# A change to a kernel

A Trainium2 kernel in Tile for eight cores. Each change is traced through the code before it is run; then its result is given, and at the end why.

## The inputs

From the reference program:

~~~python
D_MODEL = 1024
BATCH = 1
SEQ = 256
DEPTH = 2
D_MIX = D_MODEL
GLA_HEADS = 4
GLA_DV = 64
GLA_DK = GLA_DV // 2
GLA_GATE_RANK = 16
GLA_TAU = 16.0
GLA_CHUNK = 64
CONV_CH = D_MIX // 4
CONV_WIDTH = 31
SWA_Q_HEADS = 8
SWA_KV_HEADS = 2
SWA_HEAD_DIM = 64
SWA_WINDOW = 128
SWA_BLOCK = 128
D_FF = 2816
RMS_EPS = 1e-6
LN_EPS = 1e-5
kernel_name = "hybrid_gla_conformer_swa_macaron"
_drawn_inputs = setup_float32
def setup_float32(seed: int = 0) -> dict:
    key = jax.random.key(0)
    ks = jax.random.split(key, 16)
    f32 = jnp.float32
    d_in = sum(_in_proj_widths())
    nrm = lambda k, shape, scale: jax.random.normal(k, shape, f32) * scale
    return {
        "x": jax.random.normal(ks[0], (BATCH, SEQ, D_MODEL), f32),
        "norm_g": 1.0 + nrm(ks[1], (DEPTH, 6, D_MODEL), 0.05),
        "ffn_w_gate": nrm(ks[2], (DEPTH, 2, D_MODEL, D_FF), D_MODEL ** -0.5),
        "ffn_w_up": nrm(ks[3], (DEPTH, 2, D_MODEL, D_FF), D_MODEL ** -0.5),
        "ffn_w_down": nrm(ks[4], (DEPTH, 2, D_FF, D_MODEL), D_FF ** -0.5),
        "w_in": nrm(ks[5], (DEPTH, D_MODEL, d_in), D_MODEL ** -0.5),
        "gla_w_gate2": nrm(ks[6], (DEPTH, GLA_GATE_RANK, GLA_HEADS * GLA_DK), GLA_GATE_RANK ** -0.5),
        "gla_b_gate": nrm(ks[7], (DEPTH, GLA_HEADS * GLA_DK), 0.1),
        "gla_norm_g": 1.0 + nrm(ks[8], (DEPTH, GLA_HEADS, GLA_DV), 0.05),
        "conv_w": nrm(ks[9], (DEPTH, CONV_WIDTH, CONV_CH), CONV_WIDTH ** -0.5),
        "conv_b": nrm(ks[10], (DEPTH, CONV_CH), 0.02),
        "conv_ln_g": 1.0 + nrm(ks[11], (DEPTH, CONV_CH), 0.05),
        "conv_ln_b": nrm(ks[12], (DEPTH, CONV_CH), 0.02),
        "swa_sinks": nrm(ks[13], (DEPTH, SWA_Q_HEADS), 0.5),
        "w_out": nrm(ks[14], (DEPTH, D_MIX, D_MODEL), D_MIX ** -0.5),
    }
def setup_float32(seed=0):
    import zlib
    import numpy as np
    out = dict(_drawn_inputs(seed))
    spreads = {}
    factors = {'conv_ln_b': 4.034}
    for name, (base, spread) in spreads.items():
        noise = np.random.default_rng([zlib.crc32(name.encode()), seed]).standard_normal(out[name].shape)
        drawn = base * np.exp(spread * noise) if base else spread * noise
        out[name] = __import__('jax').numpy.asarray(drawn.astype(out[name].dtype))
    for name, factor in factors.items():
        out[name] = (out[name] * factor).astype(out[name].dtype)
    return out
def setup_inputs():
    return {k: jnp.asarray(v).astype(jnp.bfloat16) for k, v in setup_float32(0).items()}
~~~

## The kernel

This version passes the check below. Parts that the changes do not touch are left out, as marked.

~~~python
import numpy as np
import ml_dtypes
from concourse import mybir
import concourse.bass as bass
BF = mybir.dt.bfloat16
F32 = mybir.dt.float32
AF = mybir.ActivationFunctionType
OP = mybir.AluOpType
AX8 = ("core_a", "core_b", "hbm")
AX4 = ("core_a", "core_b")
G8 = [list(range(8))]
CH = [(0, 128), (128, 128), (256, 96)]
SYNC = mybir.DependencyInfo(mybir.DependencyClass.Sync, mybir.DependencyReason.DATA)
def input_shard_spec():
    return {
        "ffn_w_gate": (None, None, None, AX8),
        "ffn_w_up": (None, None, None, AX8),
        "ffn_w_down": (None, None, AX8, None),
        "gla_w_gate2": (None, None, AX4),
        "gla_b_gate": (None, AX4),
        "gla_norm_g": (None, AX4, "hbm"),
        "conv_w": (None, None, AX8),
        "conv_b": (None, AX8),
        "conv_ln_g": (None, AX8),
        "conv_ln_b": (None, AX8),
        "swa_sinks": (None, AX8),
    }
# ... lines 28 to 45 left out
    bias = np.stack([np.where(ok, (2.0 ** -(h + 1)) * dist, 1e30) for h in range(8)])
# ... lines 47 to 55 left out
class Op:
    bonus, dummy, cols, mode = 0.0, None, 0.0, None
    def __init__(self, eng, run, outs, ins, dur):
        self.eng, self.run, self.outs, self.ins, self.dur = eng, run, outs, ins, dur
def _is_ap(x):
    return hasattr(x, "tensor") and hasattr(x, "ap")
def _box(ap):
    d = ap.ap
    ps = max(d[0][0], 1)
    p0, f0 = divmod(ap.offset, ps)
    f1 = f0 + sum((n - 1) * st for st, n in d[1:]) + 1
    if "PSUM" in str(ap.space).upper() or ".PS" in str(ap.space).upper():
        return (ap.tensor.name, 0, 128, 0, 1 << 30)
    return (ap.tensor.name, p0, p0 + d[0][1], f0, f1)
def _free(ap):
    n = 1
    for _, c in ap.ap[1:]:
        n *= c
    return n
class Rec:
    def __init__(self, key, eng):
        self.key, self.e, self.idle = key, eng, None
    def __getattr__(self, name):
        fn = getattr(self.e, name)
        key = self.key
        def call(*a, **k):
# ... lines 82 to 85 left out
            if name == "tensor_tensor_reduce":
                outs.append(ins.pop())
            n = max(_free(x) for x in (outs[0], *ins)) if key != "PE" else _free(outs[0])
            fast = 1.0
            if key == "DVE":
                vs = [x for x in (*outs, *ins) if _free(x) > 1]
                flat = all(_box(x)[4] != 1 << 30 and x.ap[-1][0] == 1 for x in vs)
                half = all("16" in str(x.dtype) for x in vs)
                if flat and name in ("tensor_scalar", "tensor_copy"):
                    fast = 4.0 if half else 2.0
                elif flat and half and name == "tensor_tensor":
                    fast = 2.0
            wide = 0.05 if ins and _box(ins[0])[4] == 1 << 30 else 0.093
            dur = {"PE": max(0.028, n / 1950), "ACT": wide + n / 1200, "DVE": 0.065 + n / 960 / fast, "POOL": 0.3 + n * 0.0007}[key]
            if key == "ACT":
                dur += 0.093 * (("accum_out" in k) + any(_is_ap(k.get(x)) for x in ("scale", "bias")))
            if key == "PE" and "float32" in str(ins[0].dtype):
                dur *= 4
            op = Op(key, lambda: fn(*a, **k), [_box(x) for x in outs], [_box(x) for x in ins], dur)
            if key == "PE":
                op.cols = n * ins[0].shape[0] / 128
                up = lambda v: 32 if v <= 32 else 64 if v <= 64 else 128
                op.mode = (up(ins[0].shape[0]), up(aps[0].shape[0]), op.ins[0][1], op.outs[0][1])
            if key == "PE" and k.get("start") and len(aps[0].shape) == 2 and aps[0].shape[1] <= 128 and self.idle is not None:
                m, w = aps[0].shape
                op.fill = w
                op.dummy = lambda: fn(aps[0], lhsT=self.idle[:, 0:m], rhs=self.idle[:, 0:w], start=True, stop=True)
            return op
        return call
def urgent(g, p):
    r = None
    while True:
        try:
            it = g.send(r)
        except StopIteration as e:
            return e.value
        if isinstance(it, list):
            it[0].bonus = p
        elif hasattr(it, "eng"):
            it.bonus = p
        r = yield it
class Send:
    bonus = 0.0
    def __init__(self, run, dst, src, kind):
        self.run, self.eng, self.kind = run, "POOL", kind
        self.outs, self.ins, self.dur = [_box(dst)], [_box(src)], 0.06
class Load:
    eng, bonus, outs, ins = "SP", 0.0, (), ()
    def __init__(self, run, gap):
        self.run, self.gap = run, gap
class Sched:
    PHASE = 8.7
    LAT = {"PE": 0.2, "ACT": 0.145, "DVE": 0.13, "POOL": 0.15, "DMA": 0.0}
    def __init__(self):
        self.loads, self.last, self.busy = [], (-1.0, None), {}
        self.free = {"SP": 0.0, "PE": 0.0, "ACT": 0.0, "DVE": 0.0, "POOL": 0.0}
        self.w, self.r, self.alias = {}, {}, {}
        self.dma, self.mode = 0.0, None
    def _hits(self, table, box):
        for b, t, e in table.get(self.alias.get(box[0], box[0]), ()):
            if b[1] < box[2] and box[1] < b[2] and b[3] < box[4] and box[3] < b[4]:
                yield t, e
    def load(self, ap, dur, arrive=None):
        if arrive is None:
            self.free["SP"] += 0.45
            self.dma = max(self.dma, self.free["SP"] + 0.6) + dur
            arrive = self.dma + 0.9
        self.w.setdefault(_box(ap)[0], []).append((_box(ap), arrive, "DMA"))
    def ready(self, ops, eng):
        t = 0.0
        for op in ops:
            for b in op.ins:
                for end, e in self._hits(self.w, b):
                    if not (eng == "PE" and e == "PE"):
                        t = max(t, end + self.LAT[e])
            for b in op.outs:
                for table in (self.w, self.r):
                    for end, e in self._hits(table, b):
                        if e != eng:
                            t = max(t, end + self.LAT[e])
        return t
    def note(self, op, end, eng=None):
        eng = eng or op.eng
        for table, boxes in ((self.w, op.outs), (self.r, op.ins)):
            for b in boxes:
                q = table.setdefault(self.alias.get(b[0], b[0]), [])
                q[:] = [x for x in q if x[0] != b][-40:]
                q.append((b, end, eng))
    def start(self, item):
        ops = item if isinstance(item, list) else [item]
        e = ops[0].eng
        return max(self.ready(ops, e), self.free[e])
    def rate(self, t):
        return 1950 if self.busy.get(int((t + self.PHASE) / 3.4133) - 1, 0) >= 3060 else 1200
    def count(self, t, cols):
        k = int((t + self.PHASE) / 3.4133)
        self.busy[k] = self.busy.get(k, 0) + cols
    def emit(self, item, t):
        ops = item if isinstance(item, list) else [item]
        if ops[0].eng == "PE" and ops[0].dummy is not None:
            w, f = ops[0].fill, self.free["PE"] + 0.1
            while True:
                d = max(0.028, w / self.rate(f))
                if f + d > t - 0.25 - 0.1 * (t - self.free["PE"]):
                    break
                ops[0].dummy()
                self.count(f, w)
                f += d
        for op in ops:
            if isinstance(op, Send):
                self.free["POOL"] = t + op.dur
                go = t + 0.45
                d = 0.73 if op.kind else 0.37
                while self.loads and self.loads[0] <= go:
                    self.dma = max(self.dma, self.loads.pop(0)) + 0.55
                go = max(go, self.dma)
                op.run()
                self.dma = go + d
                self.note(op, go + d + 0.35, "DMA")
                res = None
            elif isinstance(op, Load):
                ap = op.run(self.last)
                if ap is not None:
                    self.loads.append(t + 1.3)
                    self.load(ap, 0, max(self.dma, t + 1.3) + 1.5)
                self.free["SP"] = t + op.gap
                res = None
            else:
                d = op.dur
                if op.eng == "PE":
                    if self.rate(t) < 1900:
                        d *= 1.62
                    if op.mode != self.mode:
                        d += 0.1
                        self.mode = op.mode
                    self.count(t, op.cols)
                t += d
                self.free[op.eng] = t
                res = op.run()
                if t > self.last[0]:
                    self.last = (t, res)
                self.note(op, t)
        return res
    def go(self, gens):
        live = [dict(g=g, item=None, kids=None, par=None, pr=i) for i, g in enumerate(gens)]
        for x in list(live):
            self.step(x, None, live)
        while live:
            best = None
            for x in live:
                if callable(x["item"]) and x["item"]():
                    self.step(x, None, live)
                    best = 0
                    break
                if x["item"] is None or callable(x["item"]):
                    continue
                st = self.start(x["item"])
                it = x["item"]
                k = (st - (it[0] if isinstance(it, list) else it).bonus, x["pr"])
                if best is None or k < best[0]:
                    best = (k, x)
            if best == 0:
                continue
            assert best is not None, "stuck"
            x = best[1]
            st = self.start(x["item"])
            self.step(x, self.emit(x["item"], st), live)
    def step(self, x, res, live):
        try:
            it = x["g"].send(res)
        except StopIteration:
            live.remove(x)
            p = x["par"]
            if p is not None:
                p["kids"] -= 1
                if p["kids"] == 0:
# ... lines 262 to 276 left out
def kernel(tc, ins, outs):
    nc = tc.nc
    V, A, P, T, S = nc.vector, nc.scalar, nc.gpsimd, nc.tensor, nc.sync
# ... lines 280 to 284 left out
    with (
        tc.sbuf_pool(name="wts", bufs=1) as wp,
        tc.sbuf_pool(name="tmp", bufs=2) as tp,
        tc.psum_pool(name="ps", bufs=1) as pp,
    ):
        turn = [0]
        def ps(shape, name):
            turn[0] += 1
            return pp.tile(shape, F32, name=name, tag=f"b{turn[0] % 2}{turn[0] // 2 % 4}", bufs=1)
        def tmp(shape, dt, name, bufs=2):
            return tp.tile(shape, dt, name=name, tag=name, bufs=bufs)
        sch = Sched()
        V_, A_, P_, T_ = Rec("DVE", V), Rec("ACT", A), Rec("POOL", P), Rec("PE", T)
        def ld(o, i, dur):
            S.dma_start(out=o, in_=i)
            sch.load(o, dur)
        A.preload_act_table_set("natural_log_exp_and_others")
        pid = S.partition_id()
        xn = [tp.tile([128, 1024], BF, name=f"xn{h}", tag=("xna", "xb2")[h], bufs=1) for h in range(2)]
        ld(xn[0][:], x_d[0, 0:128, :], 0.76)
        first = wp.tile([128, 192], BF, name="first")
        ld(first[:], first_d[:, :], 0.14)
        ld(xn[1][:], x_d[0, 128:256, :], 0.76)
        ident, eye4, selc = first[:, 0:128], first[:, 128:160], first[0:32, 160:192]
        ng = wp.tile([96, 128], BF, name="ng")
        A.dma_start(out=ng[:], in_=ins["norm_g"].rearrange("l i (c p) -> (l i c) p", p=128))
        wg, wu, wd, wd2 = {}, {}, {}, {}
        loads = {}
        def ffn_tiles(f):
            wg[f] = wp.tile([128, 8, 352], BF, name=f"wg{f}")
            wu[f] = wp.tile([128, 8, 352], BF, name=f"wu{f}")
            wd[f] = wp.tile([128, 2, 1024], BF, name=f"wd{f}")
            wd2[f] = wp.tile([96, 1024], BF, name=f"we{f}")
        def ffn_loads(f):
# ... lines 319 to 323 left out
            for k in range(0, 8, 2):
                r.append((wg[f][:, k:k + 2, :], gd[:, k:k + 2, :]))
                r.append((wu[f][:, k:k + 2, :], ud[:, k:k + 2, :]))
            for c in range(2):
                r.append((wd[f][:, c, :], dd[128 * c:128 * c + 128, :]))
            r.append((wd2[f][:], dd[256:352, :]))
            return r
        for f in range(2):
            ffn_tiles(f)
# ... lines 333 to 335 left out
        for n, (o, i) in enumerate(ffn_loads(0)):
            ld(o, i, 0.55 if n < 8 else 0.75)
        xo = wp.tile([32, 1024], BF, name="xo")
        for h in range(2):
            ld(xo[16 * h:16 * h + 16, :], x_d[0, bass.ds(pid * 16 + 128 * h, 16), :], 0.1)
        wm, wr, wn, wo = [], [], [], []
        for l in range(2):
            wm.append(wp.tile([128, 8, 176], BF, name=f"wm{l}"))
            wr.append(wp.tile([128, 8, 4, 4, 32], BF, name=f"wr{l}"))
            wn.append(wp.tile([128, 8, 160], BF, name=f"wn{l}"))
            wo.append(wp.tile([128, 1024], BF, name=f"wo{l}"))
        def mix_loads(l):
            wi = ins["w_in"][l].rearrange("(k p) f -> p k f", p=128)
            h, q = pid // 2, pid // 4
            seg = lambda off, n: wi[:, :, bass.ds(off, n)]
            r = [
                (wm[l][:, :, 160:176], wi[:, :, 768:784]),
                (wm[l][:, :, 128:160], seg(pid * 32 + 512, 32)),
                (wr[l][:, :, 1, 0, :], seg(pid * 32 + 1040, 32)),
                (wr[l][:, :, 0, 0, :], seg(pid * 32 + 784, 32)),
                (wr[l][:, :, 2, 0, :], seg(h * 32 + 128, 32)),
                (wr[l][:, :, 3, 0, :], seg(h * 32, 32)),
                (wm[l][:, :, 0:64], seg(pid * 64 + 1296, 64)),
                (wm[l][:, :, 64:128], seg(q * 64 + 1808, 64)),
                (wn[l][:, :, 0:64], seg(q * 64 + 1936, 64)),
                (wn[l][:, :, 64:96], seg(pid * 32 + 256, 32)),
                (wn[l][:, :, 96:128], seg(h * 128 + 288 - pid * 32, 32)),
            ]
            wod = ins["w_out"][l]
            r.append((wo[l][0:32, :], wod[bass.ds(pid * 32, 32), :]))
            r.append((wo[l][32:64, :], wod[bass.ds(pid * 32 + 256, 32), :]))
            r.append((wo[l][64:128, :], wod[bass.ds(pid * 64 + 512, 64), :]))
            return r
        def mix_fix(l, P=P):
            r = []
            for j in (1, 0, 2, 3):
                r.append(P.tensor_copy(wr[l][:, :, j, 1:4, :], wr[l][:, :, j, 0:1, :].broadcast_to([128, 8, 3, 32])))
            r.append(P.tensor_copy(wn[l][:, :, 128:160], wr[l][:, :, 2, 0, :]))
            return r
        cst = wp.tile([128, 1792], BF, name="cst")
        tk, tqb, tsuf, cmask = cst[:, 0:1024], cst[:, 1024:1280], cst[:, 1280:1408], cst[:, 1408:1536]
        grp, off = cst[:, 1536:1664], cst[:, 1664:1792]
        swb = wp.tile([128, 256], BF, name="swb")
        cw = wp.tile([32, 2, 32], BF, name="cw")
        V.memset(cw[:], 0.0)
        P.dma_start(out=cw[0:31, :, :], in_=ins["conv_w"].rearrange("l w c -> w l c"))
        pvb = wp.tile([64, 8], BF, name="pvb")
        P.dma_start(out=pvb[0:32, 0:2], in_=ins["gla_norm_g"].rearrange("l a p -> p (l a)"))
        P.dma_start(out=pvb[32:64, 2:4], in_=ins["conv_b"].rearrange("l p -> p l"))
        P.dma_start(out=pvb[32:64, 4:6], in_=ins["conv_ln_g"].rearrange("l p -> p l"))
        P.dma_start(out=pvb[32:64, 6:8], in_=ins["conv_ln_b"].rearrange("l p -> p l"))
        snb = wp.tile([128, 2], BF, name="snb")
        P.dma_start(out=snb[:], in_=ins["swa_sinks"].rearrange("l a -> (l a)").partition_broadcast(128))
        g2 = wp.tile([128, 2, 32], BF, name="g2")
        P.dma_start(out=g2[32:48, :, :], in_=ins["gla_w_gate2"].rearrange("l k f -> k l f"))
        P.dma_start(out=g2[48:49, :, :], in_=ins["gla_b_gate"].rearrange("l f -> (l f)").rearrange("(a l f) -> a l f", a=1, l=2))
        ld(swb[:], bias_d[bass.ds(pid, 1)].rearrange("a p f -> (a p) f"), 0.2)
        ld(cst[:], cst_d[:, :], 1.4)
        ones = wp.tile([128, 128], BF, name="ones")
        V.memset(ones[:], 1.0 / 1024)
        one1 = wp.tile([128, 32], BF, name="one1")
        V.memset(one1[:], 1.0)
        o64 = wp.tile([64, 32], BF, name="o64")
        V.memset(o64[:], 1.0 / 64)
        onf = wp.tile([128, 32], F32, name="onf")
        V.memset(onf[:], 1.0 / 4096)
        eps6 = wp.tile([128, 1], F32, name="eps6")
        V.memset(eps6[:], 1e-6)
        eps5 = wp.tile([128, 1], F32, name="eps5")
        V.memset(eps5[:], 1e-5)
        gl = []
        for h in range(2):
            gl.append(wp.tile([128, 128], BF, name=f"gl{h}"))
            P.memset(gl[h][32:64, :], 1.0)
        U = []
        for l in range(2):
            U.append(wp.tile([128, 288], BF, name=f"U{l}"))
            P.memset(U[l][:], 0.0)
        gn = wp.tile([128, 12, 8], F32, name="gn")
        xr = [wp.tile([128, 8, 16], F32, name=f"xr{h}") for h in range(2)]
        h0 = [wp.tile([128, 8, 128], BF, name=f"h0{h}") for h in range(2)]
        pv = wp.tile([64, 8], F32, name="pv")
        sn = wp.tile([128, 2], F32, name="sn")
        nb = wp.tile([64, 4], F32, name="nb")
        V.memset(nb[0:32, :], 0.0)
        fft = [[wp.tile([128, 257], F32, name=f"ff{l}{h}") for h in range(2)] for l in range(2)]
        wkt = [wp.tile([64, 256], BF, name=f"kt{l}") for l in range(2)]
        dg = [wp.tile([128, 8, 32], BF, name=f"dg{l}") for l in range(2)]
        hT = {}
        def bc(g, n):
            return g.unsqueeze(2).broadcast_to([128, 8, n])
        r1 = [wp.tile([128, 8, 128], BF, name=f"ra{i}") for i in range(12)]
        r2 = [wp.tile([128, 8, 128], BF, name=f"rb{i}") for i in range(10)]
        rs = [wp.tile([128, 256], F32, name=f"rs{i}") for i in range(4)]
        fin = [wp.tile([128, 1024], BF, name=f"fin{i}") for i in range(2)]
# ... lines 431 to 438 left out
        ) as cc:
            sem = iter(cc.sems)
            def loader():
                def run(last):
                    if sent[0] >= 39 and done[0] < 2 or sent[0] >= 50 and done[1] < 2:
                        return None
                    o, i = queue.pop(0)
                    d = S.dma_start(out=o, in_=i)
                    tc.add_manual_dep(d.ins, last[1].ins.name, SYNC, reason="paced")
                    sent[0] += 1
                    return o
                while queue:
                    k = sent[0]
                    yield Load(run, 0.6 if k < 14 else 1.4)
                    if sent[0] > k and sent[0] in nfix:
                        for op in mix_fix(nfix[sent[0]], P_):
                            yield op
                        fixed.append(1)
            def exch(dst, src, big=True, **kw):
                def run():
                    s = next(sem)
                    inc = cc.remote_dma_broadcast_einops(dst, src, remote_sem=s, **kw)
                    cc.wait_inc(s, inc, acquire=[dst])
                return Send(run, dst, src, big)
            def half(h):
                fl = set()
                need = lambda k: (lambda: k in fl)
                def tmp(shape, dt, name, bufs=1):
                    t = tp.tile(shape, dt, name=name, tag=f"{name}{h}", bufs=bufs)
                    sch.alias[_box(t[:])[0]] = f"{name}{h}"
                    return t
                def ps(i, shape, name):
                    t = pp.tile(shape, F32, name=name, tag=f"b{h}{i}", bufs=1)
                    sch.alias[_box(t[:])[0]] = f"b{h}{i}"
                    return t
                def sigm(t, shape, name, rows=slice(None)):
                    e = tmp(shape, F32, name)
                    yield A_.activation(e[rows], t, AF.Exp, scale=-1.0)
                    yield A_.activation(e[rows], e[rows], AF.Ln, bias=1.0)
                    yield A_.activation(e[rows], e[rows], AF.Exp, scale=-1.0)
                    return e
                def rsqrt(out, in_, name, eps=eps6):
                    n, p0 = in_.shape[-1], in_.shape[0]
                    t = tmp([128, n], F32, name)
                    yield A_.activation(t[0:p0], in_, AF.Ln, bias=eps[0:p0, 0:1])
                    yield A_.activation(out, t[0:p0], AF.Exp, scale=-0.5)
                def push(da, db, dst):
                    snd = tmp([128, 8, 8, 16], BF, "snd")
                    yield A_.activation(snd[:, :, 0:4, :].rearrange("p s c t -> p c s t"),
                                        da[:].rearrange("p c (s t) -> p c s t", t=16), AF.Copy)
                    yield V_.tensor_copy(snd[:, :, 4:6, :].rearrange("p s c t -> p c s t"),
                                         db[:, 0:2].rearrange("p c (s t) -> p c s t", t=16))
                    yield A_.activation(snd[:, :, 6:8, :].rearrange("p s c t -> p c s t"),
                                        db[:, 2:4].rearrange("p c (s t) -> p c s t", t=16), AF.Copy)
                    yield exch(dst[:], snd[:].rearrange("p s c t -> p s (c t)"), rearrange="R P S F -> S P R F")
                def ffn(f, dst):
# ... lines 495 to 498 left out
                    G = {}
                    def pe():
                        for nm, w, bs in (("g", wg[f], (0, 1)), ("u", wu[f], (2, 3))):
                            for i, cs in enumerate(((0, 1), (2,))):
                                p_ = G[nm, i] = ps(bs[i], [128, 2, 128], nm)
                                for c in cs:
                                    o, m = CH[c]
                                    yield [T_.matmul(p_[0:m, c - cs[0], :], lhsT=w[:, k, o:o + m], rhs=rhs(k), start=k == 0, stop=k == 7) for k in range(8)]
                                fl.add((nm, i))
                    def sil(i, cs):
                        n, m = len(cs), slice(0, CH[cs[-1]][1])
                        yield need(("g", i))
                        t = tmp([128, n, 128], F32, f"ft{i}")
                        yield V_.tensor_scalar(t[m], G["g", i][m, 0:n], -40.0, None, OP.max)
                        s_ = yield from sigm(t[m], [128, n, 128], f"ff{i}", m)
                        yield V_.tensor_tensor(t[m], t[m], s_[m], OP.mult)
                        yield need(("u", i))
                        yield V_.tensor_tensor(act[m, cs[0]:cs[-1] + 1, :], t[m], G["u", i][m, 0:n], OP.mult)
                        fl.add(("a", i))
                    def down():
                        yield need(("a", 0))
                        D = [ps(0, [128, 4, 128], "da"), None]
                        mm = lambda c, j: T_.matmul(
                            D[c // 4][:, c % 4, :],
                            lhsT=wd[f][:, j, 128 * c:128 * c + 128] if j < 2 else wd2[f][:, 128 * c:128 * c + 128],
                            rhs=act[0:CH[j][1], j, :], start=j == 0, stop=j == 2)
                        yield need(("a", 1))
                        yield [mm(c, j) for c in range(4) for j in range(3)]
                        D[1] = ps(1, [128, 4, 128], "db")
                        yield [mm(c, j) for c in range(4, 8) for j in range(3)]
                        G["d"] = D
# ... lines 530 to 532 left out
                def post(src, gi, last, dst):
# ... lines 534 to 571 left out
                    v = dst[:].rearrange("p r (c t) -> p r c t", t=16)
                    hT[h] = lambda k: v[:, :, k, :]
                    hT[h, "r"] = v
                def mixer(l, dst, rst):
                    fl.clear()
                    yield lambda: len(fixed) > l and setup
                    rhs, src = hT[h], hT[h, "r"]
                    lo, t0 = 256 - 128 * (h + 1), 128 * h
                    c32 = slice(32, 64)
                    oc = tmp([128, 128], BF, "oc")
                    zc, zz = tmp([64, 128], F32, "zc"), tmp([64, 128], F32, "zz")
                    G = {}
                    def proj(p_, w):
                        return [T_.matmul(p_, lhsT=w(k), rhs=rhs(k), start=k == 0, stop=k == 7) for k in range(8)]
                    rp = lambda j: (lambda k: wr[l][:, k, j].rearrange("p a b -> p (a b)"))
                    def pe():
                        pga = ps(2, [128, 256], "pga")
                        G["pg"], G["pa"] = pga[:, 0:128], pga[:, 128:256]
                        yield proj(G["pa"], rp(0))
                        yield proj(G["pg"], rp(1))
                        fl.add("pg")
                        pzz = ps(0, [128, 160], "pz")
                        G["pz"], G["z"] = pzz[0:48, 0:128], pzz[:, 128:160]
                        yield proj(G["pz"], lambda k: wm[l][:, k, 128:176])
                        fl.add("pz")
                        pkq = ps(1, [128, 256], "pkq")
                        G["pk"], G["pq"] = pkq[:, 0:128], pkq[:, 128:256]
                        yield proj(G["pk"], rp(2))
                        yield proj(G["pq"], rp(3))
                        fl.add("pk")
                        p1n = ps(3, [128, 288], "p1")
                        G["p1"], G["pn"] = p1n[:, 0:128], p1n[:, 128:288]
                        yield proj(G["p1"], lambda k: wm[l][:, k, 0:128])
                        yield need("hc")
                        yield [T_.matmul(G["pn"], lhsT=G["hc"][:, k].rearrange("p r t -> p (r t)"), rhs=wn[l][:, k, :], start=k == 0, stop=k == 7) for k in range(8)]
                        fl.add("pn")
                    def hcopy():
                        hc = G["hc"] = tmp([128, 8, 8, 16], BF, "hc")
                        yield P_.tensor_copy(hc[:], src.rearrange("p r c t -> p c r t"))
                        fl.add("hc")
                    def gate():
                        yield need("pz")
                        z, pz = G["z"], G["pz"]
                        yield V_.tensor_copy(gl[h][32:48, :], pz[32:48, :])
                        yield T_.matmul(z, lhsT=gl[h][32:49, :], rhs=g2[32:49, l, :], start=True, stop=True)
                        az = tmp([128, 32], F32, "az")
                        yield A_.activation(az[:], z, AF.Abs)
                        yield A_.activation(az[:], az[:], AF.Exp, scale=-1.0)
                        yield A_.activation(az[:], az[:], AF.Ln, bias=1.0)
                        gz = tmp([128, 32], F32, "gz")
                        yield V_.scalar_tensor_tensor(gz[:], z, 0.0, az[:], OP.min, OP.subtract)
                        gb = tmp([128, 4, 32], BF, "gb")
                        G["gb"] = gb
                        yield V_.tensor_scalar(gb[:], gz[:].unsqueeze(1).broadcast_to([128, 4, 32]), -76.8, None, OP.max)
                        yield V_.tensor_scalar(zc[0:32], pz[0:32, :], -40.0, None, OP.max)
                        dk = ps(0, [128, 512], "dk")
                        yield [T_.matmul(dk[32 * s:32 * s + 32, 0:256], lhsT=gb[:, 0, :], rhs=tk[:, 256 * s:256 * s + 256], start=True, stop=True) for s in range(4)] + [
                            T_.matmul(dk[:, 256:512], lhsT=gb[:].rearrange("p a b -> p (a b)"), rhs=tqb, start=True, stop=False),
                            T_.matmul(dk[:, 256:384], lhsT=grp, rhs=off, start=False, stop=True)]
                        ek = tmp([128, 512], F32, "ek")
                        yield A_.activation(ek[:], dk[:], AF.Exp)
                        yield need("pk")
                        kk = tmp([128, 2, 128], BF, "kk")
                        yield V_.tensor_tensor(kk[:], ek[:, 0:256].rearrange("p (a t) -> p a t", a=2), G["pk"].unsqueeze(1).broadcast_to([128, 2, 128]), OP.mult)
                        qq = tmp([128, 2, 128], BF, "qq")
                        yield V_.scalar_tensor_tensor(qq[:], ek[:, 256:512].rearrange("p (a t) -> p a t", a=2), 32 ** -0.5,
                                                      G["pq"].unsqueeze(1).broadcast_to([128, 2, 128]), OP.mult, OP.mult)
                        ato = ps(1, [128, 384], "at")
                        at, og, om = ato[:, 0:128], ato[0:64, 128:256], ato[0:32, 256:384]
                        ev = lambda v, a: v.rearrange("p (i a t) -> p i a t", a=2, t=16)[:, :, a, :]
                        yield [T_.matmul(ev(at, a), lhsT=kk[:, a, :], rhs=ev(qq[:, 0, :], a), start=True, stop=True) for a in range(2)]
                        atb = tmp([128, 128], BF, "atb")
                        yield V_.tensor_tensor(atb[:], at, cmask, OP.mult)
                        yield need("nt")
                        nt = nat[h, l]
                        if h == 1:
                            yield lambda: l in st_
                        yield [T_.matmul(og, lhsT=nt[:, 64:128], rhs=atb[:], start=True, stop=h == 0)] + (
                            [T_.matmul(og, lhsT=st_[l][:], rhs=qq[0:32, 1, :], start=False, stop=True)] if h else [])
                        osq = tmp([64, 128], BF, "osq")
                        yield A_.activation(osq[:], og, AF.Square)
                        yield T_.matmul(om, lhsT=o64[:], rhs=osq[:], start=True, stop=True)
                        orr = tmp([32, 128], F32, "orr")
                        ou = tmp([32, 128], F32, "ou")
                        yield V_.scalar_tensor_tensor(ou[:], og[0:32, :], pv[0:32, l:l + 1], zc[0:32], OP.mult, OP.mult)
                        yield from rsqrt(orr[:], om, "lo")
                        yield P_.tensor_tensor(zz[0:32, :], ou[:], orr[:], OP.mult)
                        fl.add("oc0")
                    def state():
                        yield need("lm")
                        yield need("oc0")
                        gb, nt = G["gb"], nat[h, l]
                        sus = ps(2, [128, 96], "su")
                        su, sp_ = sus[:, 0:32], sus[0:32, 32:96]
                        yield T_.matmul(su, lhsT=tsuf, rhs=gb[:, 0, :], start=True, stop=True)
                        es = tmp([128, 32], F32, "es")
                        yield A_.activation(es[:], su, AF.Exp)
                        kh = tmp([128, 32], BF, "kh")
                        yield V_.tensor_tensor(kh[:], es[:], nt[:, 128:160], OP.mult)
                        yield T_.matmul(sp_, lhsT=kh[:], rhs=nt[:, 64:128], start=True, stop=True)
                        stt = tmp([32, 64], BF, "stt")
                        yield V_.tensor_copy(stt[:], sp_)
                        st_[l] = stt
                    def conv():
                        yield need("pg")
                        tg = tmp([128, 128], F32, "tg")
                        yield V_.tensor_scalar(tg[:], G["pg"], -40.0, None, OP.max)
                        tg = yield from sigm(tg[:], [128, 128], "cg")
                        for s in range(3):
                            q = slice(32 * s, 32 * s + 32)
                            yield V_.tensor_tensor(U[l][q, t0 + 30 - s:t0 + 158 - s], tg[q, :], G["pa"][q, :], OP.mult)
                            if s == 0:
                                yield A_.activation(U[l][96:128, t0 + 27:t0 + 155], U[l][0:32, t0 + 30:t0 + 158], AF.Copy)
                        ucol[h, l] = 1
                        if h == 1:
                            yield lambda: (0, l) in ucol
                        ysp = ps(2, [128, 384], "y")
                        y, sp = ysp[:, 0:128], ysp[0:16, 128:384]
                        yield [T_.matmul(y[32:64, :], lhsT=dg[l][:, g, :], rhs=U[l][:, t0 + 4 * g:t0 + 4 * g + 128], start=g == 0, stop=g == 7) for g in range(8)]
                        yy = tmp([64, 2, 128], BF, "yy")
                        yf = tmp([64, 128], F32, "yf")
                        yield V_.tensor_scalar(yy[c32, 0, :], y[c32, :], pv[c32, 2 + l:3 + l], None, OP.add)
                        yield A_.activation(yy[c32, 1, :], y[c32, :], AF.Square, bias=pv[c32, 2 + l:3 + l])
                        yield V_.tensor_scalar(yf[c32], y[c32, :], pv[c32, 2 + l:3 + l], None, OP.add)
                        yield T_.matmul(sp, lhsT=one1[c32, 0:16], rhs=yy[c32].rearrange("p a t -> p (a t)"), start=True, stop=True)
                        sts = tmp([16, 256], F32, "sts")
                        e = yield V_.tensor_copy(sts[:], sp)
                        yield exch(rst[:], sts[:], big=False, repeat="R p f -> S (R p) f")
                        lm = ps(2, [128, 256], "lm")
                        yield T_.matmul(lm[32:64, :], lhsT=onf[:], rhs=rst[:], start=True, stop=True)
                        mq = tmp([64, 128], F32, "mq")
                        yield A_.activation(mq[c32], lm[c32, 0:128], AF.Square)
                        dl = tmp([64, 128], F32, "dl")
                        yield V_.tensor_tensor(dl[c32], yf[c32], lm[c32, 0:128], OP.subtract)
                        vr = tmp([64, 128], F32, "vr")
                        yield V_.tensor_tensor(vr[c32], lm[c32, 128:256], mq[c32], OP.subtract)
                        yield V_.tensor_scalar(vr[c32], vr[c32], 0.0, None, OP.max)
                        yield A_.activation(vr[c32], vr[c32], AF.Ln, bias=eps5[c32, 0:1])
                        fl.add("lm")
                        rl = tmp([64, 128], F32, "rl")
                        yield A_.activation(rl[c32], vr[c32], AF.Exp, scale=-0.5)
                        dg_ = tmp([64, 128], F32, "dg_")
                        yield V_.scalar_tensor_tensor(dg_[c32], dl[c32], pv[c32, 4 + l:5 + l], rl[c32], OP.mult, OP.mult)
                        yield V_.tensor_scalar(zc[c32], dg_[c32], nb[c32, 2 + l:3 + l], None, OP.max)
                        yield P_.tensor_scalar(zz[c32], dg_[c32], pv[c32, 6 + l:7 + l], None, OP.add)
                        yield need("oc0")
                        e = tmp([64, 128], F32, "ce")
                        yield A_.activation(e[:], zc[:], AF.Exp, scale=-1.0, bias=nb[:, l:l + 1])
                        yield A_.activation(e[:], e[:], AF.Ln, bias=1.0)
                        yield A_.activation(e[:], e[:], AF.Exp, scale=-1.0)
                        yield V_.tensor_tensor(oc[0:64, :], zz[:], e[:], OP.mult)
                    def swa():
                        yield need("pn")
                        qT = tmp([64, 128], BF, "qT")
                        yield A_.activation(qT[:], G["p1"][0:64, :], AF.Copy, scale=-0.125)
# ... lines 727 to 760 left out
                def first_norm():
# ... lines 762 to 775 left out
                    D = [ps(0, [128, 4, 128], "da"), ps(1, [128, 4, 128], "db")]
# ... lines 777 to 784 left out
                def own_x():
                    xps = ps(3, [128, 8, 16], "xps")
                    yield [T_.matmul(xps[:, c, :], lhsT=xo[:, 128 * c:128 * c + 128], rhs=ident[0:32, 16 * h:16 * h + 16], start=True, stop=True) for c in range(8)]
                    yield V_.tensor_copy(xr[h][:], xps[:])
                    if h == 0:
                        for i in (1, 5, 7, 11):
                            yield V_.tensor_scalar(gn[:, i, :], gn[:, i, :], 0.5, None, OP.mult)
# ... lines 792 to 805 left out
                for s in range(6):
# ... lines 807 to 818 left out
                    X = urgent(post(b1, 6 * l + 2 * j + 1, s == 5, r2[2 * s + h] if s < 5 else None), 0.4)
# ... lines 820 to 824 left out
            E = mybir.EngineType
# ... lines 826 to 828 left out
~~~

## The check

Each version is built for the chip and then run in the instruction-level simulator with its race detector on. The run must end, and the outputs must be finite and agree with the reference within bounds. A version can fail by a data race, a semaphore race, a deadlock, NaN or inf, wrong values, a read of memory that it has not written, or a refusal by the build. The simulator fills memory that was never written with NaN and refuses most reads of bytes that still belong to an earlier tile. Tile gives a tile its slot at its first write; tiles of one tag take their slots in the order in which the code first writes them, while other ready work may be reordered; a deadlock over slots is found when the kernel is built.

## Change 1, to the kernel above

~~~diff
--- before.py
+++ after.py
@@ -10,6 +10,7 @@
 AX4 = ("core_a", "core_b")
 G8 = [list(range(8))]
 CH = [(0, 128), (128, 128), (256, 96)]
+PREF = {}
 SYNC = mybir.DependencyInfo(mybir.DependencyClass.Sync, mybir.DependencyReason.DATA)
 def input_shard_spec():
     return {
@@ -101,6 +102,8 @@
                 dur += 0.093 * (("accum_out" in k) + any(_is_ap(k.get(x)) for x in ("scale", "bias")))
             if key == "PE" and "float32" in str(ins[0].dtype):
                 dur *= 4
+            if key == "DVE":
+                dur += 0.065 * any(_is_ap(x) and _free(x) == 1 and n > 1 for x in (*a[2:], *k.values()))
             op = Op(key, lambda: fn(*a, **k), [_box(x) for x in outs], [_box(x) for x in ins], dur)
             if key == "PE":
                 op.cols = n * ins[0].shape[0] / 128
@@ -139,8 +142,8 @@
     def __init__(self):
         self.loads, self.last, self.busy = [], (-1.0, None), {}
         self.free = {"SP": 0.0, "PE": 0.0, "ACT": 0.0, "DVE": 0.0, "POOL": 0.0}
-        self.w, self.r, self.alias = {}, {}, {}
-        self.dma, self.mode = 0.0, None
+        self.w, self.r, self.alias, self.label = {}, {}, {}, {}
+        self.dma, self.mode, self.warm = 0.0, None, 0.0
     def _hits(self, table, box):
         for b, t, e in table.get(self.alias.get(box[0], box[0]), ()):
             if b[1] < box[2] and box[1] < b[2] and b[3] < box[4] and box[3] < b[4]:
@@ -158,6 +161,10 @@
                 for end, e in self._hits(self.w, b):
                     if not (eng == "PE" and e == "PE"):
                         t = max(t, end + self.LAT[e])
+                if b[4] == 1 << 30:
+                    for end, e in self._hits(self.r, b):
+                        if e != eng:
+                            t = max(t, end + self.LAT[e])
             for b in op.outs:
                 for table in (self.w, self.r):
                     for end, e in self._hits(table, b):
@@ -171,6 +178,11 @@
                 q = table.setdefault(self.alias.get(b[0], b[0]), [])
                 q[:] = [x for x in q if x[0] != b][-40:]
                 q.append((b, end, eng))
+    def pref(self, op):
+        if not op.outs:
+            return 0.0
+        nm = op.outs[0][0]
+        return PREF.get(self.label.get(nm, nm), 0.0)
     def start(self, item):
         ops = item if isinstance(item, list) else [item]
         e = ops[0].eng
@@ -183,7 +195,7 @@
     def emit(self, item, t):
         ops = item if isinstance(item, list) else [item]
         if ops[0].eng == "PE" and ops[0].dummy is not None:
-            w, f = ops[0].fill, self.free["PE"] + 0.1
+            w, f = ops[0].fill, max(self.free["PE"] + 0.1, self.warm)
             while True:
                 d = max(0.028, w / self.rate(f))
                 if f + d > t - 0.25 - 0.1 * (t - self.free["PE"]):
@@ -241,7 +253,8 @@
                     continue
                 st = self.start(x["item"])
                 it = x["item"]
-                k = (st - (it[0] if isinstance(it, list) else it).bonus, x["pr"])
+                op = it[0] if isinstance(it, list) else it
+                k = (st - op.bonus - self.pref(op), x["pr"])
                 if best is None or k < best[0]:
                     best = (k, x)
             if best == 0:
@@ -298,16 +311,18 @@
         def ld(o, i, dur):
             S.dma_start(out=o, in_=i)
             sch.load(o, dur)
+        ng = wp.tile([96, 128], BF, name="ng")
+        A.dma_start(out=ng[:], in_=ins["norm_g"].rearrange("l i (c p) -> (l i c) p", p=128))
+        sch.load(ng[:], 0, 4.0)
         A.preload_act_table_set("natural_log_exp_and_others")
         pid = S.partition_id()
         xn = [tp.tile([128, 1024], BF, name=f"xn{h}", tag=("xna", "xb2")[h], bufs=1) for h in range(2)]
         ld(xn[0][:], x_d[0, 0:128, :], 0.76)
         first = wp.tile([128, 192], BF, name="first")
         ld(first[:], first_d[:, :], 0.14)
+        sch.warm = sch.dma + 1.0
         ld(xn[1][:], x_d[0, 128:256, :], 0.76)
         ident, eye4, selc = first[:, 0:128], first[:, 128:160], first[0:32, 160:192]
-        ng = wp.tile([96, 128], BF, name="ng")
-        A.dma_start(out=ng[:], in_=ins["norm_g"].rearrange("l i (c p) -> (l i c) p", p=128))
         wg, wu, wd, wd2 = {}, {}, {}, {}
         loads = {}
         def ffn_tiles(f):
@@ -338,10 +353,11 @@
         xo = wp.tile([32, 1024], BF, name="xo")
         for h in range(2):
             ld(xo[16 * h:16 * h + 16, :], x_d[0, bass.ds(pid * 16 + 128 * h, 16), :], 0.1)
-        wm, wr, wn, wo = [], [], [], []
+        wa, wm, wr, wn, wo = [], [], [], [], []
         for l in range(2):
-            wm.append(wp.tile([128, 8, 176], BF, name=f"wm{l}"))
-            wr.append(wp.tile([128, 8, 4, 4, 32], BF, name=f"wr{l}"))
+            wa.append(wp.tile([128, 8, 112], BF, name=f"wa{l}"))
+            wm.append(wp.tile([128, 8, 128], BF, name=f"wm{l}"))
+            wr.append(wp.tile([128, 8, 2, 4, 32], BF, name=f"wr{l}"))
             wn.append(wp.tile([128, 8, 160], BF, name=f"wn{l}"))
             wo.append(wp.tile([128, 1024], BF, name=f"wo{l}"))
         def mix_loads(l):
@@ -349,12 +365,12 @@
             h, q = pid // 2, pid // 4
             seg = lambda off, n: wi[:, :, bass.ds(off, n)]
             r = [
-                (wm[l][:, :, 160:176], wi[:, :, 768:784]),
-                (wm[l][:, :, 128:160], seg(pid * 32 + 512, 32)),
-                (wr[l][:, :, 1, 0, :], seg(pid * 32 + 1040, 32)),
-                (wr[l][:, :, 0, 0, :], seg(pid * 32 + 784, 32)),
-                (wr[l][:, :, 2, 0, :], seg(h * 32 + 128, 32)),
-                (wr[l][:, :, 3, 0, :], seg(h * 32, 32)),
+                (wr[l][:, :, 0, 0, :], seg(h * 32 + 128, 32)),
+                (wr[l][:, :, 1, 0, :], seg(h * 32, 32)),
+                (wa[l][:, :, 96:112], wi[:, :, 768:784]),
+                (wa[l][:, :, 64:96], seg(pid * 32 + 512, 32)),
+                (wa[l][:, :, 32:64], seg(pid * 32 + 1040, 32)),
+                (wa[l][:, :, 0:32], seg(pid * 32 + 784, 32)),
                 (wm[l][:, :, 0:64], seg(pid * 64 + 1296, 64)),
                 (wm[l][:, :, 64:128], seg(q * 64 + 1808, 64)),
                 (wn[l][:, :, 0:64], seg(q * 64 + 1936, 64)),
@@ -368,9 +384,9 @@
             return r
         def mix_fix(l, P=P):
             r = []
-            for j in (1, 0, 2, 3):
+            for j in range(2):
                 r.append(P.tensor_copy(wr[l][:, :, j, 1:4, :], wr[l][:, :, j, 0:1, :].broadcast_to([128, 8, 3, 32])))
-            r.append(P.tensor_copy(wn[l][:, :, 128:160], wr[l][:, :, 2, 0, :]))
+            r.append(P.tensor_copy(wn[l][:, :, 128:160], wr[l][:, :, 0, 0, :]))
             return r
         cst = wp.tile([128, 1792], BF, name="cst")
         tk, tqb, tsuf, cmask = cst[:, 0:1024], cst[:, 1024:1280], cst[:, 1280:1408], cst[:, 1408:1536]
@@ -465,11 +481,12 @@
                 need = lambda k: (lambda: k in fl)
                 def tmp(shape, dt, name, bufs=1):
                     t = tp.tile(shape, dt, name=name, tag=f"{name}{h}", bufs=bufs)
-                    sch.alias[_box(t[:])[0]] = f"{name}{h}"
+                    sch.alias[_box(t[:])[0]] = sch.label[_box(t[:])[0]] = f"{name}{h}"
                     return t
                 def ps(i, shape, name):
                     t = pp.tile(shape, F32, name=name, tag=f"b{h}{i}", bufs=1)
                     sch.alias[_box(t[:])[0]] = f"b{h}{i}"
+                    sch.label[_box(t[:])[0]] = f"{name}{h}"
                     return t
                 def sigm(t, shape, name, rows=slice(None)):
                     e = tmp(shape, F32, name)
@@ -585,19 +602,14 @@
                         return [T_.matmul(p_, lhsT=w(k), rhs=rhs(k), start=k == 0, stop=k == 7) for k in range(8)]
                     rp = lambda j: (lambda k: wr[l][:, k, j].rearrange("p a b -> p (a b)"))
                     def pe():
-                        pga = ps(2, [128, 256], "pga")
-                        G["pg"], G["pa"] = pga[:, 0:128], pga[:, 128:256]
-                        yield proj(G["pa"], rp(0))
-                        yield proj(G["pg"], rp(1))
+                        pga = ps(2, [128, 128], "pga")
+                        G["pa"], G["pg"], G["pr"], G["pl"] = pga[0:32], pga[32:64], pga[64:96], pga[96:112]
+                        yield proj(pga[0:112, :], lambda k: wa[l][:, k, :])
                         fl.add("pg")
-                        pzz = ps(0, [128, 160], "pz")
-                        G["pz"], G["z"] = pzz[0:48, 0:128], pzz[:, 128:160]
-                        yield proj(G["pz"], lambda k: wm[l][:, k, 128:176])
-                        fl.add("pz")
                         pkq = ps(1, [128, 256], "pkq")
                         G["pk"], G["pq"] = pkq[:, 0:128], pkq[:, 128:256]
-                        yield proj(G["pk"], rp(2))
-                        yield proj(G["pq"], rp(3))
+                        yield proj(G["pk"], rp(0))
+                        yield proj(G["pq"], rp(1))
                         fl.add("pk")
                         p1n = ps(3, [128, 288], "p1")
                         G["p1"], G["pn"] = p1n[:, 0:128], p1n[:, 128:288]
@@ -610,10 +622,12 @@
                         yield P_.tensor_copy(hc[:], src.rearrange("p r c t -> p c r t"))
                         fl.add("hc")
                     def gate():
-                        yield need("pz")
-                        z, pz = G["z"], G["pz"]
-                        yield V_.tensor_copy(gl[h][32:48, :], pz[32:48, :])
+                        yield need("pg")
+                        z = ps(0, [128, 32], "z")[:]
+                        yield V_.tensor_copy(gl[h][32:48, :], G["pl"])
                         yield T_.matmul(z, lhsT=gl[h][32:49, :], rhs=g2[32:49, l, :], start=True, stop=True)
+                        yield V_.tensor_scalar(zc[0:32], G["pr"], -40.0, None, OP.max)
+                        fl.add("zc")
                         az = tmp([128, 32], F32, "az")
                         yield A_.activation(az[:], z, AF.Abs)
                         yield A_.activation(az[:], az[:], AF.Exp, scale=-1.0)
@@ -623,7 +637,6 @@
                         gb = tmp([128, 4, 32], BF, "gb")
                         G["gb"] = gb
                         yield V_.tensor_scalar(gb[:], gz[:].unsqueeze(1).broadcast_to([128, 4, 32]), -76.8, None, OP.max)
-                        yield V_.tensor_scalar(zc[0:32], pz[0:32, :], -40.0, None, OP.max)
                         dk = ps(0, [128, 512], "dk")
                         yield [T_.matmul(dk[32 * s:32 * s + 32, 0:256], lhsT=gb[:, 0, :], rhs=tk[:, 256 * s:256 * s + 256], start=True, stop=True) for s in range(4)] + [
                             T_.matmul(dk[:, 256:512], lhsT=gb[:].rearrange("p a b -> p (a b)"), rhs=tqb, start=True, stop=False),
@@ -674,25 +687,26 @@
                         st_[l] = stt
                     def conv():
                         yield need("pg")
-                        tg = tmp([128, 128], F32, "tg")
+                        tg = tmp([32, 128], F32, "tg")
                         yield V_.tensor_scalar(tg[:], G["pg"], -40.0, None, OP.max)
-                        tg = yield from sigm(tg[:], [128, 128], "cg")
+                        tg = yield from sigm(tg[:], [32, 128], "cg")
                         for s in range(3):
                             q = slice(32 * s, 32 * s + 32)
-                            yield V_.tensor_tensor(U[l][q, t0 + 30 - s:t0 + 158 - s], tg[q, :], G["pa"][q, :], OP.mult)
+                            yield V_.tensor_tensor(U[l][q, t0 + 30 - s:t0 + 158 - s], tg[:], G["pa"], OP.mult)
                             if s == 0:
                                 yield A_.activation(U[l][96:128, t0 + 27:t0 + 155], U[l][0:32, t0 + 30:t0 + 158], AF.Copy)
                         ucol[h, l] = 1
                         if h == 1:
                             yield lambda: (0, l) in ucol
+                        yield need("zc")
                         ysp = ps(2, [128, 384], "y")
                         y, sp = ysp[:, 0:128], ysp[0:16, 128:384]
                         yield [T_.matmul(y[32:64, :], lhsT=dg[l][:, g, :], rhs=U[l][:, t0 + 4 * g:t0 + 4 * g + 128], start=g == 0, stop=g == 7) for g in range(8)]
                         yy = tmp([64, 2, 128], BF, "yy")
                         yf = tmp([64, 128], F32, "yf")
-                        yield V_.tensor_scalar(yy[c32, 0, :], y[c32, :], pv[c32, 2 + l:3 + l], None, OP.add)
-                        yield A_.activation(yy[c32, 1, :], y[c32, :], AF.Square, bias=pv[c32, 2 + l:3 + l])
                         yield V_.tensor_scalar(yf[c32], y[c32, :], pv[c32, 2 + l:3 + l], None, OP.add)
+                        yield A_.activation(yy[c32, 1, :], yf[c32], AF.Square)
+                        yield V_.tensor_copy(yy[c32, 0, :], yf[c32])
                         yield T_.matmul(sp, lhsT=one1[c32, 0:16], rhs=yy[c32].rearrange("p a t -> p (a t)"), start=True, stop=True)
                         sts = tmp([16, 256], F32, "sts")
                         e = yield V_.tensor_copy(sts[:], sp)
@@ -701,12 +715,12 @@
                         yield T_.matmul(lm[32:64, :], lhsT=onf[:], rhs=rst[:], start=True, stop=True)
                         mq = tmp([64, 128], F32, "mq")
                         yield A_.activation(mq[c32], lm[c32, 0:128], AF.Square)
-                        dl = tmp([64, 128], F32, "dl")
-                        yield V_.tensor_tensor(dl[c32], yf[c32], lm[c32, 0:128], OP.subtract)
                         vr = tmp([64, 128], F32, "vr")
                         yield V_.tensor_tensor(vr[c32], lm[c32, 128:256], mq[c32], OP.subtract)
                         yield V_.tensor_scalar(vr[c32], vr[c32], 0.0, None, OP.max)
                         yield A_.activation(vr[c32], vr[c32], AF.Ln, bias=eps5[c32, 0:1])
+                        dl = tmp([64, 128], F32, "dl")
+                        yield V_.tensor_tensor(dl[c32], yf[c32], lm[c32, 0:128], OP.subtract)
                         fl.add("lm")
                         rl = tmp([64, 128], F32, "rl")
                         yield A_.activation(rl[c32], vr[c32], AF.Exp, scale=-0.5)
~~~

### Trace

1. The hunks in order.
   - `PREF = {}` is added, a module-level empty dict.
   - `Rec.call` adds 0.065 to `dur` for DVE operations with a one-element AP argument.
   - `Sched` gains `label` and `warm`. `ready` counts PSUM reads against other engines' reads. `pref` enters the pick key. `emit` starts dummies no earlier than `warm`.
   - The `ng` tile and its ACT-queue DMA move ahead of the table preload. `sch.load(ng[:], 0, 4.0)` and `sch.warm` are set.
   - `wa` [128,8,112] is new, `wm` shrinks from 176 to 128 columns, and `wr` goes from 4 to 2 groups.
   - `mix_loads` is reordered and `mix_fix` re-indexed.
   - `pga` (tag `b{h}2`) is now one 112-row projection. The bank 0 tile `pzz` is replaced by `z`, made in `gate`.
   - `conv` uses `tg` [32,128], waits on `need("zc")`, reorders yf/yy and moves `dl`.

2. Scheduler code. Can `pref` fail on an item? `Load` has `outs = ()`, which returns 0.0. `Send` and `Op` have lists of boxes whose element 0 is a name. `PREF` is empty, so every answer is 0.0 and the key is the old one. Callables and `None` are skipped by `continue` before this point. In `Rec`, `_is_ap(x)` guards `_free(x)`, and `n` is set above. Only the modelled times change, so emission order may shift.

3. Can `warm` loop for ever? `f` starts at `max(...)`, and a larger `f` meets the break test sooner; `d >= 0.028` advances it otherwise. It ends.

4. `ng`: the tile is made and then written by its DMA, and later readers come after in the code. `sch.load` with `arrive=4.0` only appends to `sch.w`. The rows are 2*6*8 = 96, matching [96,128].

5. Weights by column. Before: `pa` was `wr` 0 (784), `pg` `wr` 1 (1040), `pk` `wr` 2 (h*32+128), `pq` `wr` 3 (h*32), `wm` 128:160 was column 512 and 160:176 column 768. After: `wa` 0:32 is 784, 32:64 is 1040, 64:96 is 512, 96:112 is 768; `wr` 0 is h*32+128 and `wr` 1 is h*32. `rp(0)` feeds `pk` and `rp(1)` feeds `pq`. `wn[..128:160]` copies `wr` 0, the same key columns as old group 2. All 112 columns of `wa` are written.

6. Does the pacing still load things before they are read? The list had 11+3 = 14 entries and has 14 now. `nfix` is in lines left out, but the old `mix_fix` read entries 2 to 5, so a correct firing point lies after entry 5. The new fix reads only entries 0 and 1, and `wa` is entries 2 to 5. `len(fixed) > l` therefore still follows all of them. `wm` 0:128, `wn` and `wo` keep positions 6 to 13.

7. Space per partition and layer: `wr` 8192 to 4096 bytes, `wm` 2816 to 2048, `wa` +1792. That is 3072 bytes less.

8. The projection: `pga[0:112, :]`, lhsT [128,112], rhs [128,8,16], so N = 128 and 512 bytes of one bank. `k == 0` starts and `k == 7` stops one group, with no second group in the bank. The dummy takes `m, w = 112, 128` and writes the same region before the real start, which overwrites. Rows 112 to 127 are never written; are they read? The readers are `pga[0:32]`, `[32:64]`, `[64:96]` and `[96:112]`, so no.

9. Operand legality of the new shifts. `V_.tensor_copy(gl[h][32:48, :], G["pl"])` reads from partition 96 and writes at 32; `zc[0:32]` reads from 64; `tg` reads from 32 and writes at 0. All starts are multiples of 32 with at most 32 rows. `tensor_tensor(U[l][q, ...], tg[:], G["pa"])` has one SBUF and one PSUM input, both from partition 0, with output at 0, 32 and 64. The Trainium skill's VectorE page puts the hang hazard on two SBUF tensor inputs starting in different quadrants, and models an output quadrant apart from the input's; only one input here is in SBUF. One PSUM tensor input per instruction also stays within the PSUM page's limit. Shapes are [32,128] throughout, and U receives the values the replicated weights gave before.

10. Bank 2 hand-over, the sharpest place. `y = ps(2, ...)` reuses the slot of `pga`, and `pga` now has readers in another generator. Suspicion: could `y` be written in trace order before `gate` has read `pl` and `pr`? `gate` emits the `gl` copy, the `z` matmul, then `V_.tensor_scalar(zc[0:32], G["pr"], ...)`, then `fl.add("zc")`. `conv` holds at `yield need("zc")` before `ysp`. Its own reads of `pg` and `pa` come earlier in its own order. So all four readers precede `y`, for both halves and layers. `fl.clear()` at the mixer's head empties the flag for l = 1, so a stale "zc" cannot let it pass.

11. Can that wait close a cycle? `gate` up to "zc" needs "pg", bank 0 and `g2`; nothing there waits on `conv`. For h = 1 `conv` also waits for `(0, l) in ucol`, which half 0 sets before its own "zc" wait. No generator cycle.

12. Bank 0: `z` is written in `gate` and last read by `scalar_tensor_tensor(gz...)`, emitted before the `dk` matmuls. The earlier occupant is the FFN's "da"; `mixer` takes its `rhs` from `hT`, which the end of `post` sets. The bodies of `post` and `swa` are partly left out. `swa` starts only at `need("pn")`. In the old code `z` was likewise still being read by `gate` around that time, so a bank 0 tile there would have been exposed to the same interleaving with `z` and `dk`.

13. Are removed names still used? Printed lines no longer mention `G["pz"]`, `G["z"]`, "pz", `rp(2)`, `rp(3)` or `wm` above column 128.

14. `yf = y + b` in fp32, `yy` row 1 is Square(yf), row 0 is its bf16 copy: the same numbers as before. `yf` is written before both readers, across engines by tracked dependencies. `sp` shares the bank with `y` but starts after those reads through `yy`.

15. `dl` moves after the Ln but stays before `fl.add("lm")`. `state` writes `sus` in bank 2 only after `need("lm")`, so the mq, vr and dl reads of `lm` precede it.

16. Cross-engine access to one PSUM bank within one tile is ordered by the tracker of same-bank pairs. The exchange count and the semaphores taken by `next(sem)` are untouched, and every core runs the same emitted order.

17. Weighing: no printed line yields a fault. The riskiest new access is `gate`'s read of `pga[64:112]`, while `conv` wants the bank for `y`; `yield need("zc")` closes it. What remains is the unseen code around bank 0 and the shifted emission order. The forecast is a pass.

Verdict before the run: it passes the check (chance of passing: 86 in 100).

### Result

The version passed the check.

## Why change 1 passed

A near version deadlocked:

~~~text
concourse.bass_interp.DeadlockException: Deadlock detected!
Tile y_944 (needed by I-952, InstMatmult from kernel.py::107) is waiting for a slot of tag 'b12' of pool 'ps' (bufs=1); all of that tag's slots are held by pga_777.
If the tiles on a line above must be live at the same time, raise bufs= for their tag or give some of them another tag.
Core 0, ins I-953, InstMatmult from kernel.py::107 deadlocked waiting for instruction I-952, InstMatmult from kernel.py::107 to start in instruction I-953
Core 0, ins I-954, InstMatmult from kernel.py::107 deadlocked waiting for instruction I-953, InstMatmult from kernel.py::107 to start in instruction I-954
[cut]
~~~

From that version to this one:

~~~diff
--- before.py
+++ after.py
@@ -628,4 +628,5 @@
                         yield T_.matmul(z, lhsT=gl[h][32:49, :], rhs=g2[32:49, l, :], start=True, stop=True)
                         yield V_.tensor_scalar(zc[0:32], G["pr"], -40.0, None, OP.max)
+                        fl.add("zc")
                         az = tmp([128, 32], F32, "az")
                         yield A_.activation(az[:], z, AF.Abs)
@@ -698,4 +699,5 @@
                         if h == 1:
                             yield lambda: (0, l) in ucol
+                        yield need("zc")
                         ysp = ps(2, [128, 384], "y")
                         y, sp = ysp[:, 0:128], ysp[0:16, 128:384]
~~~

The riskiest spot is bank 2 of each half. `pga = ps(2, [128, 128], "pga")` now has readers in two generators. `conv` reads `G["pg"]` and `G["pa"]`, and `gate` reads `G["pl"]` and `G["pr"]`, which used to come from `pzz` in bank 0. `ysp = ps(2, [128, 384], "y")` takes the same tag with `bufs=1`.

The rule comes from the statement of the check and the message: tiles of one tag are first written in code order, and `y` gets the slot only when `pga` has no reader left. `conv`'s own flow does not order `gate`'s two reads before `y`.

`fl.add("zc")`, placed after `gate`'s last read of `pga`, and `yield need("zc")`, placed before `ysp`, do that. The flag is per half, and `fl.clear()` resets it for each mixer.

The near version lacks exactly these two lines. Its build reports that `y_944` waits for a slot of tag 'b12' held by `pga_777`: half 1, bank 2. `conv`'s own reads of `pga` come before `y` in its code, and the two missing lines only hold `y` back until `gate` has read, so it was a `gate` read of `pga` that was emitted after the `y` matmuls; the message does not name the read. No program resulted, so nothing reached a chip.

In this version `gate` reaches the flag without waiting on `conv`, so the new wait closes no generator cycle.

The trace in hindsight. The forecast was right. Step 10 decided it: it named the reuse of `pga`'s slot by `y` and the "zc" pair that orders it, and step 11 checked that the wait itself makes no cycle. The near version's message confirms that this was the live risk.



Step 6 rested on `nfix` and step 12 on parts of `post` and `swa`, all left out; step 12 also leaned on the old code's exposure. The pass settles both for this build and run, as well as the doubt about a shifted emission order. It settles nothing about the chip.

To carry over. To check when a change packs several results into one PSUM tile read by different generators, in a tag with `bufs=1` and under `manual_schedule`: that every reader is emitted before the next tile of that tag is first written, for instance by a flag set after the last read.
